# A change to a kernel

A Trainium2 kernel in Tile for eight cores. Each change is traced through the code before it is run; then its result is given, and at the end why.

## The inputs

From the reference program:

~~~python
D_MODEL = 1024
BATCH = 1
SEQ = 512
DEPTH = 1
DEC_BATCH = 1
DEC_SEQ = 512
PAST_LEN = 128
HEAD_DIM = 64
N_HEADS = 8
N_KV_HEADS = 2
GROUP = N_HEADS // N_KV_HEADS
WINDOW = 128
BLOCK = 128
NUM_BUCKETS = 32
MAX_DISTANCE = 128
F_GROUPS = 4
F_CH = 128
ATTN_W = N_HEADS * HEAD_DIM
FOUR_W = F_GROUPS * F_CH
MIX_W = ATTN_W + FOUR_W
Q_COLS = ATTN_W
KV_COLS = N_KV_HEADS * HEAD_DIM
IN_COLS = Q_COLS + 2 * KV_COLS + FOUR_W
D_FF = 2816
CONV_W = 3
EPS = 1e-5
ALPHA = (2.0 * DEPTH) ** 0.25
BETA = (8.0 * DEPTH) ** -0.25
kernel_name = "hybrid_swa_fnet_convffn_encoder"
_drawn_inputs = setup_float32
def setup_float32(seed: int = 0) -> dict:
    key = jax.random.key(0)
    ks = jax.random.split(key, 24)
    f32 = jnp.float32
    nrm = lambda k, shape, s: jax.random.normal(k, shape, f32) * s
    w_qk = nrm(ks[2], (DEPTH, D_MODEL, Q_COLS + KV_COLS), D_MODEL ** -0.5)
    w_v = nrm(ks[3], (DEPTH, D_MODEL, KV_COLS), BETA * D_MODEL ** -0.5)
    w_fin = nrm(ks[4], (DEPTH, D_MODEL, FOUR_W), D_MODEL ** -0.5)
    return {
        "x_prompt": nrm(ks[0], (BATCH, SEQ, D_MODEL), 1.0),
        "x_sample": nrm(ks[1], (DEC_BATCH, DEC_SEQ, D_MODEL), 1.0),
        "ln_in_g": 1.0 + nrm(ks[5], (D_MODEL,), 0.05),
        "ln_in_b": nrm(ks[6], (D_MODEL,), 0.02),
        "rel_table": nrm(ks[7], (NUM_BUCKETS, N_HEADS), 0.5),
        "w_in": jnp.concatenate([w_qk, w_v, w_fin], axis=-1),
        "attn_sink": nrm(ks[8], (DEPTH, N_HEADS), 0.5),
        "w_fourier": nrm(ks[9], (DEPTH, F_GROUPS, F_CH, F_CH), BETA * F_CH ** -0.5),
        "g_attn": 1.0 + nrm(ks[10], (DEPTH, ATTN_W), 0.05),
        "g_fourier": 1.0 + nrm(ks[11], (DEPTH, FOUR_W), 0.05),
        "w_o": nrm(ks[12], (DEPTH, MIX_W, D_MODEL), BETA * MIX_W ** -0.5),
        "ln1_g": 1.0 + nrm(ks[13], (DEPTH, D_MODEL), 0.05),
        "ln1_b": nrm(ks[14], (DEPTH, D_MODEL), 0.02),
        "w_up": nrm(ks[15], (DEPTH, D_MODEL, 2 * D_FF), D_MODEL ** -0.5),
        "conv_w": nrm(ks[16], (DEPTH, CONV_W, 2 * D_FF), CONV_W ** -0.5),
        "conv_b": nrm(ks[17], (DEPTH, 2 * D_FF), 0.02),
        "w_down": nrm(ks[18], (DEPTH, D_FF, D_MODEL), BETA * D_FF ** -0.5),
        "ln2_g": 1.0 + nrm(ks[19], (DEPTH, D_MODEL), 0.05),
        "ln2_b": nrm(ks[20], (DEPTH, D_MODEL), 0.02),
    }
def setup_float32(seed=0):
    import zlib
    import numpy as np
    out = dict(_drawn_inputs(seed))
    spreads = {}
    factors = {'attn_sink': 27.461,
     'g_attn': 3.241,
     'g_fourier': 3.343,
     'ln1_b': 2.73,
     'conv_b': 6.542,
     'ln2_b': 2.95}
    for name, (base, spread) in spreads.items():
        noise = np.random.default_rng([zlib.crc32(name.encode()), seed]).standard_normal(out[name].shape)
        drawn = base * np.exp(spread * noise) if base else spread * noise
        out[name] = __import__('jax').numpy.asarray(drawn.astype(out[name].dtype))
    for name, factor in factors.items():
        out[name] = (out[name] * factor).astype(out[name].dtype)
    return out
def setup_inputs():
    return {k: jnp.asarray(v).astype(jnp.bfloat16) for k, v in setup_float32(0).items()}
~~~

## The kernel

This version passes the check below.

~~~python
import contextlib
import numpy as np
import concourse.bass as bass
import concourse.tile as tile
from concourse import mybir
from concourse.libnrt import (
    PhysicalAddress,
    get_dma_mask_from_physical,
    logical_to_physical_core_id,
)
BF = mybir.dt.bfloat16
F32 = mybir.dt.float32
ACTF = mybir.ActivationFunctionType
ALU = mybir.AluOpType
ENG = mybir.EngineType
AXX = mybir.AxisListType.X
ALPHA = 2.0 ** 0.25
EPS = 1e-5
NEG = -1.0e30
NARMS = 256
CV = 24
GROUPS = [list(range(8))]
def input_shard_spec():
    four = ("core_b", "hbm")
    return {
        "rel_table": (None, four),
        "attn_sink": (None, four),
        "w_fourier": (None, four, None, None),
        "w_down": (None, four, None),
    }
def _bf16(a):
    import ml_dtypes
    return np.ascontiguousarray(a).astype(ml_dtypes.bfloat16)
def _bucket(rel):
    n = abs(rel)
    b = n if n < 8 else 8 + sum(n >= t for t in (12, 16, 23, 32, 46, 64, 91))
    return b + (16 if rel > 0 else 0)
def _constants():
    onehot = np.zeros((33, 512))
    for i in range(512):
        rel = i - 255
        if abs(rel) <= 128:
            onehot[_bucket(rel), i] = 1.0
        else:
            onehot[32, i] = 1.0
    eye = np.eye(128)
    c = np.arange(128)
    ang = 2.0 * np.pi * ((c[:, None] * c[None, :]) % 128) / 128.0
    s = np.arange(512)
    angs = 2.0 * np.pi * ((s[:, None] * s[None, :]) % 512) / 512.0
    mats = np.concatenate([eye, eye[::-1], np.cos(ang), -np.sin(ang)], axis=1)
    seq = np.concatenate([np.cos(angs), np.sin(angs)], axis=1)
    return _bf16(onehot), _bf16(mats), _bf16(seq)
def _phys(arm, rank):
    base = arm.logical - arm.logical % 8
    return logical_to_physical_core_id(base + rank, arm.node_id_4, trn_type="TRN2")
def _engines(mask, n, taken=0):
    free = [e for e in range(16) if (mask & ~taken) >> e & 1]
    return sum(1 << e for e in free[:n])
def kernel(tc, ins, outs):
    nc = tc.nc
    every = {ENG.PE, ENG.Activation, ENG.DVE, ENG.Pool, ENG.SP}
    with contextlib.ExitStack() as order:
        order.enter_context(tc.manual_schedule(engines=every))
        _body(tc, nc, ins, outs, order, every)
def _body(tc, nc, ins, outs, order, every):
    onehot_np, mats_np, seq_np = _constants()
    onehot_d = nc.inline_tensor(onehot_np, name="c_onehot")
    mats_d = nc.inline_tensor(mats_np, name="c_mats")
    seq_d = nc.inline_tensor(seq_np, name="c_seq")
    toep_d = nc.dram_tensor("toeplitz_row", [2, 512], BF)
    pid = nc.partition_id()
    r4 = pid % 4
    kvh = (pid % 4) // 2
    with (
        tc.sbuf_pool(name="const", bufs=1) as cp,
        tc.sbuf_pool(name="work", bufs=2) as wp,
        contextlib.ExitStack() as stack,
    ):
        front = contextlib.ExitStack()
        fp = front.enter_context(tc.sbuf_pool(name="front", bufs=1))
        mixa = cp.tile([128, 4, 128], BF, name="mixa")
        mixf = cp.tile([128, 4, 128], BF, name="mixf")
        x1t = [cp.tile([128, 4, 2, 128], BF, name="x1t%d" % i) for i in range(4)]
        xg = [fp.tile([128, 4, 2, 128], BF, name="xg%d" % i) for i in range(4)]
        prt = [[cp.tile([128, 512], BF, name="prt%d%d" % (q, hh)) for hh in range(2)] for q in range(3)]
        got = [[cp.tile([128, 512], BF, name="got%d%d" % (hh, q)) for q in range(1, 8)] for hh in range(2)]
        shared = [mixa[:], mixf[:]]
        shared += [t[:] for t in x1t + xg]
        shared += [t[:] for t in prt[0] + prt[1] + prt[2] + got[0] + got[1]]
        cc = stack.enter_context(tc.collective(replica_groups=GROUPS, sems=30, shared_outs=shared))
        sems = list(cc.sems)
        S_MA, S_MF = sems[:2]
        S_X1, S_IN = sems[2:6], sems[6:10]
        S_PRT = [sems[10:12], sems[12:14], sems[14:16]]
        S_GOT = [[None] + sems[16 + 7 * hh:23 + 7 * hh] for hh in range(2)]
        pools = contextlib.ExitStack()
        stack.enter_context(pools)
        pp = [pools.enter_context(tc.psum_pool(name="psa", bufs=3))]
        nbufs = {"s": 3, "t": 2, "o": 1, "m": 2}
        def ps(shape, dt=F32, tag="m"):
            if nbufs is None or len(pp) > 1:
                return pp[-1].tile(shape, dt, name="ps", tag="ps")
            return pp[0].tile(shape, dt, name="ps" + tag, tag=tag, bufs=nbufs[tag])
        HC = [slice(0, 512), slice(512, 1024)]
        x_sb = fp.tile([128, 1024], BF, name="x_sb")
        xh = fp.tile([128, 1024], BF, name="xh")
        w_in = ins["w_in"]
        wsrc = w_in[0].rearrange("(k p) c -> p k c", p=128)
        wi = [fp.tile([128, 8, 128], BF, name="wi%d" % i) for i in range(3)]
        mats = cp.tile([128, 512], BF, name="mats")
        veca = cp.tile([16, 128], BF, name="veca")
        tab = cp.tile([33, 2], BF, name="tab")
        nc.vector.memset(tab[:], NEG)
        oneh = cp.tile([33, 512], BF, name="oneh")
        nc.sync.dma_start(out=mats[:], in_=mats_d[:])
        for arm in tc.SwitchCoreId([ENG.SP], n=NARMS):
            rank = arm.logical % 8
            src = ins["x_prompt"] if rank < 4 else ins["x_sample"]
            for hh in range(2):
                nc.sync.dma_start(out=x_sb[:, HC[hh]], in_=src[0, rank % 4 * 128:(rank % 4 + 1) * 128, HC[hh]])
        nc.sync.dma_start(out=veca[0:8, :], in_=ins["ln_in_g"].rearrange("(k p) -> k p", p=128))
        nc.sync.dma_start(out=veca[8:16, :], in_=ins["ln_in_b"].rearrange("(k p) -> k p", p=128))
        nc.sync.dma_start(out=tab[0:32, :], in_=ins["rel_table"][:, :])
        nc.sync.dma_start(out=oneh[:], in_=onehot_d[:])
        for g in range(2):
            nc.sync.dma_start(out=wi[0][:, :, 64 * g:64 * g + 64], in_=wsrc[:, :, bass.ds(kvh * 64 + (512 + 128 * g), 64)])
        nc.sync.dma_start(out=wi[1][:], in_=wsrc[:, :, bass.ds(r4 * 128, 128)])
        wf = cp.tile([128, 128], BF, name="wf")
        seq = fp.tile([128, 4, 1024], BF, name="seq")
        wo = cp.tile([128, 8, 1024], BF, name="wo")
        wu = cp.tile([128, 8, 2, 704], BF, name="wu")
        wd = cp.tile([128, 6, 1024], BF, name="wd")
        vecb = cp.tile([24, 128], BF, name="vecb")
        vecc = cp.tile([44, 128], BF, name="vecc")
        osrc = ins["w_o"][0].rearrange("(k p) c -> p k c", p=128)
        usrc = ins["w_up"][0].rearrange("(k p) (s c) -> p k s c", p=128, s=2)
        dsrc = ins["w_down"][0]
        def load_up(k):
            for s in range(2):
                nc.sync.dma_start(out=wu[:, k:k + 2, s, :], in_=usrc[:, k:k + 2, s, bass.ds(r4 * 704, 704)])
        def load_late():
            small = [(slice(16, 20), ins["g_attn"][0]), (slice(20, 24), ins["g_fourier"][0]),
                     (slice(0, 8), ins["ln1_g"][0]), (slice(8, 16), ins["ln1_b"][0])]
            small = [(vecb[rows, :], v.rearrange("(k p) -> k p", p=128)) for rows, v in small]
            cw, cb = ins["conv_w"], ins["conv_b"]
            for j in range(4):
                src = cw[0, j] if j < 3 else cb[0]
                row = j * 11
                for s in range(2):
                    small.append((vecc[row + 5 * s:row + 5 * s + 5, :], src[bass.ds(r4 * 704 + 2816 * s, 640)].rearrange("(k p) -> k p", p=128)))
                small.append((
                    vecc[row + 10:row + 11, :].rearrange("o (s p) -> o s p", s=2),
                    src.rearrange("(o s c) -> o s c", o=1, s=2)[:, :, bass.ds(r4 * 704 + 640, 64)],
                ))
            def some(n):
                for _ in range(n):
                    o, i = small.pop(0)
                    nc.sync.dma_start(out=o, in_=i)
            nc.sync.dma_start(out=wi[2][:], in_=wsrc[:, :, bass.ds(r4 * 128 + 768, 128)])
            nc.sync.dma_start(out=wf[:], in_=ins["w_fourier"][0, 0])
            nc.sync.dma_start(out=seq[:], in_=seq_d.rearrange("(k p) c -> p k c", p=128))
            some(4)
            nc.sync.dma_start(out=wo[:, 4:8, :], in_=osrc[:, 4:8, :])
            some(4)
            nc.sync.dma_start(out=wo[:, 0:4, :], in_=osrc[:, 0:4, :])
            some(4)
            load_up(0)
            some(4)
            load_up(2)
        def load_up_last(gate):
            for k in (4, 6):
                for s in range(2):
                    nc.gpsimd.tensor_copy(wu[:, k, s, 0:1], gate)
            load_up(4)
            load_up(6)
        def load_down(gate):
            for k in (0, 3):
                nc.gpsimd.tensor_copy(wd[:, k, 0:1], gate)
            nc.gpsimd.tensor_copy(wd[0:64, 5, 0:1], gate[0:64, :])
            nc.sync.dma_start(out=wd[:, 0:3, :], in_=dsrc[0:384, :].rearrange("(k p) c -> p k c", p=128))
            nc.sync.dma_start(out=wd[:, 3:5, :], in_=dsrc[384:640, :].rearrange("(k p) c -> p k c", p=128))
            nc.sync.dma_start(out=wd[0:64, 5, :], in_=dsrc[640:704, :])
        bias_t = fp.tile([128, 2, 386], BF, name="bias_t")
        sinkb = cp.tile([128, 2], BF, name="sinkb")
        nc.gpsimd.dma_start(out=sinkb[:], in_=ins["attn_sink"].broadcast_to([128, 2]))
        def bcast(v, name):
            t = cp.tile([128, 1024], BF, name=name)
            nc.gpsimd.dma_start(out=t[:], in_=v.rearrange("(o c) -> o c", o=1).broadcast_to([128, 1024]))
            return t
        ident = mats[:, 0:128]
        anti = mats[:, 128:256]
        mhalf = cp.tile([128, 4], F32, name="mhalf")
        nc.vector.memset(mhalf[:], -0.5)
        ones = cp.tile([128, 1], BF, name="ones")
        nc.vector.memset(ones[:], 1.0)
        qz = fp.tile([128, 2, 512], BF, name="qz")
        nc.vector.memset(qz[64:128, 0, :], 0.0)
        nc.vector.memset(qz[0:64, 1, :], 0.0)
        gt = cp.tile([128, 6, 512], BF, name="gt")
        nc.vector.memset(gt[64:128, 5, :], 0.0)
        nc.vector.memset(wd[64:128, 5, :], 0.0)
        warm = cp.tile([128, 1], F32, name="warm")
        nc.scalar.activation(warm[:], mhalf[:, 0:1], ACTF.Exp)
        def keep_warm(n):
            junk = ps([128, 512])
            for _ in range(n):
                nc.tensor.matmul(junk[:], ident, mats[:], start=True, stop=True)
        va_ps = ps([128, 16], BF)
        nc.tensor.transpose(va_ps[:], veca[:], ident[0:16, 0:16])
        vta = cp.tile([128, 16], F32, name="vta")
        nc.scalar.copy(vta[:], va_ps[:])
        vtab = cp.tile([128, 16], BF, name="vtab")
        nc.scalar.copy(vtab[:], va_ps[:])
        def inv_sqrt(v, eps, tag, scale=1.0):
            ve = wp.tile([128, 1], F32, name="ve" + tag, tag="ve")
            nc.vector.tensor_scalar(ve[:], v, scale, eps, ALU.mult, ALU.add)
            rs = wp.tile([128, 1], F32, name="rs" + tag, tag="rs", bufs=4)
            nc.gpsimd.tensor_tensor(rs[:], ve[:], mhalf[:, 0:1], ALU.pow)
            return rs
        xo = fp.tile([128, 8, 128], BF, name="xo")
        def flip(j):
            tp = ps([128, 2, 128], BF, "stst"[j])
            for k in range(2):
                kb = 2 * j + k
                nc.tensor.transpose(tp[:, k, :], xh[:, kb * 128:(kb + 1) * 128], ident)
            (nc.vector.tensor_copy if j % 2 else nc.scalar.copy)(xo[:, 2 * j:2 * j + 2, :], tp[:])
        wig = [fp.tile([128, 8, 128], BF, name="wig%d" % i) for i in range(3)]
        pb = [cp.tile([128, 1], F32, name="pb%d" % i) for i in range(3)]
        pbq = cp.tile([128, 1], F32, name="pbq")
        def fold_bias(m):
            p = ps([128, 1])
            for k in range(8):
                nc.tensor.matmul(p[:], wi[m][:, k, :], vtab[:, 8 + k:9 + k], start=(k == 0), stop=(k == 7))
            nc.scalar.copy(pb[m][:], p[:])
            if m == 1:
                nc.scalar.mul(pbq[:], pb[1][:], 0.125)
        def fold(eng, m, k0, k1):
            g = vtab[:, k0:k1].rearrange("p (k o) -> p k o", o=1).broadcast_to([128, k1 - k0, 128])
            eng.tensor_tensor(wig[m][:, k0:k1, :], wi[m][:, k0:k1, :], g, ALU.mult)
        kk = fp.tile([128, 512], BF, name="kk")
        vv = fp.tile([128, 512], BF, name="vv")
        uT = fp.tile([128, 512], BF, name="uT")
        def proj_mm(p, m, ks):
            for k in ks:
                nc.tensor.matmul(p[:].rearrange("p (a b) -> p a b", a=4), wig[m][:, k, :], xg[k // 2][:, :, k % 2, :], start=(k == 0), stop=(k == 7))
        v2 = fp.tile([128, 4, 128], BF, name="v2")
        def v_nat():
            v_ps = ps([128, 4, 64], BF, "t")
            for b in range(4):
                nc.tensor.transpose(v_ps[:, b, :], vv[64:128, b * 128:(b + 1) * 128], mats[64:128, 64:128])
            nc.vector.tensor_copy(v2[:, :, 0:64], v_ps[:])
            nc.vector.tensor_copy(v2[:, :, 64:128], v_ps[:])
        sda = cp.tile([128, 4, 128], BF, name="sda")
        sdf = cp.tile([128, 4, 128], BF, name="sdf")
        def geo(b):
            lo = 1 if b > 0 else 129
            hi = 385 if b < 3 else 257
            c0, c1 = (129, 386) if b == 0 else ((0, 257) if b == 3 else (1, 386))
            return lo, hi, c0, c1
        un = {}
        def score(b, h):
            lo, hi, c0, c1 = geo(b)
            k0 = (b - 1) * 128
            s_ps = ps([128, 386], F32, "s")
            nc.tensor.matmul(s_ps[:, c0:c1], anti, bias_t[:, h, c0:c1], start=True, stop=False)
            nc.tensor.matmul(s_ps[:, lo:hi], qz[:, h, b * 128:(b + 1) * 128], kk[:, k0 + lo - 1:k0 + hi - 1], start=False, stop=True)
            m = wp.tile([128, 1], F32, name="m", tag="m", bufs=4)
            nc.vector.tensor_reduce(m[:], s_ps[:, c0:c1], AXX, ALU.max, negate=True)
            pr = wp.tile([128, 386], BF, name="pr", tag="pr", bufs=4)
            sm = wp.tile([128, 1], F32, name="sm", tag="sm", bufs=4)
            nc.scalar.activation(pr[:, c0:c1], s_ps[:, c0:c1], ACTF.Exp, bias=m[:], accum_out=sm[:])
            un[b, h] = pr, sm
        def soft(b, h):
            pr, sm = un[b, h]
            dg = wp.tile([128, 128], BF, name="dg", tag="dg", bufs=4)
            rc = wp.tile([128, 1], F32, name="rc", tag="rc", bufs=4)
            nc.vector.reciprocal(rc[:], sm[:])
            nc.vector.tensor_scalar(dg[:], ident, rc[:], None, ALU.mult)
            un[b, h] = pr, dg
        def turn(b):
            j0 = 1 if b == 0 else 0
            j1 = 2 if b == 3 else 3
            pt = wp.tile([128, 3, 2, 128], BF, name="pt", tag="pt")
            for h in range(2):
                pr, dg = un[b, h]
                ptp = ps([128, 3, 128], F32, "t")
                for j in range(j0, j1):
                    nc.tensor.matmul(ptp[:, j, :], pr[:, 1 + j * 128:129 + j * 128], dg[:], start=True, stop=True)
                nc.scalar.copy(pt[:, j0:j1, h, :], ptp[:, j0:j1, :])
            un[b] = pt, j0, j1
        def values(b):
            pt, j0, j1 = un[b]
            o_ps = ps([128, 256], F32, "o")
            for j in range(j0, j1):
                nc.tensor.matmul(o_ps[:], v2[:, b - 1 + j, :], pt[:, j].rearrange("p h q -> p (h q)"), start=(j == j0), stop=(j == j1 - 1))
            nc.vector.tensor_copy(sda[0:64, b, :], o_ps[0:64, 0:128])
            nc.vector.tensor_copy(sda[64:128, b, :], o_ps[64:128, 128:256])
        def to_owner(steps, dst, src, sem):
            for arm in tc.SwitchCoreId([ENG.Pool], n=NARMS):
                rank = arm.logical % 8
                me = _phys(arm, rank)
                for i in steps:
                    to = _phys(arm, rank // 4 * 4 + i)
                    cc.remote_dma(
                        dst(rank % 4), src(i), remote_sem=sem,
                        pid=PhysicalAddress.from_phys(to).pnc, routing_id=arm.pa.rid,
                        dma_engine_mask=get_dma_mask_from_physical(me, to),
                    )
        def fused(*sets):
            for arm in tc.SwitchCoreId([ENG.Pool], n=NARMS):
                rank = arm.logical % 8
                me = _phys(arm, rank)
                for dst, src, sem in sets:
                    taken, tr = 0, []
                    for j in range(4):
                        to = _phys(arm, rank // 4 * 4 + j)
                        mask = _engines(get_dma_mask_from_physical(me, to), 4, taken)
                        taken |= mask
                        pa = PhysicalAddress.from_phys(to)
                        tr.append(bass.RemoteDMATransfer(
                            dma_engine_mask=mask,
                            src=src(j),
                            dst=bass.Dst(dst(rank % 4), rid=arm.pa.rid, pnc=pa.pnc, write_sem=sem.sem),
                        ))
                    cc.remote_dma_fused(tr)
        t_ps = ps([2, 512])
        nc.tensor.matmul(t_ps[:], tab[:], oneh[:], start=True, stop=True)
        t_sb = cp.tile([2, 512], BF, name="t_sb")
        nc.scalar.copy(t_sb[:], t_ps[:])
        nc.sync.dma_start(out=toep_d[:], in_=t_sb[:])
        nc.sync.dma_start(
            out=bias_t[:, :, 1:385],
            in_=bass.AP(tensor=toep_d, offset=0, ap=[[1, 128], [512, 2], [1, 384]]),
        )
        load_late()
        keep_warm(3)
        st = wp.tile([128, 2, 6], F32, name="stx", tag="st")
        for hh in range(2):
            nc.vector.bn_stats(st[:, hh, :], x_sb[:, HC[hh]])
        mv = wp.tile([128, 2], F32, name="mvx", tag="mv", bufs=4)
        nc.vector.bn_aggr(mv[:], st[:].rearrange("p a b -> p (a b)"))
        rs = inv_sqrt(mv[:, 1:2], EPS, "x")
        for hh in range(2):
            nc.vector.tensor_scalar(xh[:, HC[hh]], x_sb[:, HC[hh]], mv[:, 0:1], rs[:], ALU.subtract, ALU.mult)
        for j in range(4):
            flip(j)
        fused(*[
            (lambda q, i=i: xg[i][:, q], lambda j, i=i: xo[:, 2 * i:2 * i + 2, :], S_IN[i])
            for i in range(4)
        ])
        for i in range(4):
            cc.wait_inc(S_IN[i], 16, acquire=[xg[i][:]])
        fold(nc.vector, 0, 0, 4)
        fold(nc.gpsimd, 0, 4, 8)
        fold(nc.vector, 1, 0, 4)
        fold(nc.vector, 1, 4, 8)
        fold_bias(0)
        fold_bias(1)
        gin_b = bcast(ins["ln_in_g"], "gin_b")
        bin_b = bcast(ins["ln_in_b"], "bin_b")
        keep_warm(6)
        fold(nc.gpsimd, 2, 0, 8)
        xown = cp.tile([128, 1024], BF, name="xown")
        nc.gpsimd.tensor_tensor(xown[:], xh[:], gin_b[:], ALU.mult)
        xr = cp.tile([128, 1024], F32, name="xr")
        nc.gpsimd.tensor_tensor(xr[:], xown[:], bin_b[:], ALU.add)
        for c in (0, 385):
            nc.vector.tensor_copy(bias_t[:, :, c:c + 1], sinkb[:].rearrange("p (h u) -> p h u", u=1))
        pkv = ps([128, 512], F32, "s")
        pq = ps([128, 512], F32, "s")
        pf = ps([128, 512])
        for k in (0, 2, 4):
            proj_mm(pkv, 0, (k, k + 1))
            proj_mm(pq, 1, (k, k + 1))
        proj_mm(pkv, 0, (6, 7))
        proj_mm(pq, 1, (6, 7))
        for c in (slice(0, 256), slice(256, 512)):
            nc.vector.tensor_scalar(kk[0:64, c], pkv[0:64, c], pb[0][0:64, :], None, ALU.add)
            nc.vector.tensor_copy(kk[64:128, c], kk[0:64, c])
        nc.vector.tensor_scalar(vv[64:128, :], pkv[64:128, :], pb[0][64:128, :], None, ALU.add)
        nc.scalar.activation(qz[0:64, 0, :], pq[0:64, :], ACTF.Identity, bias=pbq[0:64, :], scale=0.125)
        nc.scalar.activation(qz[64:128, 1, :], pq[64:128, :], ACTF.Identity, bias=pbq[64:128, :], scale=0.125)
        order.close()
        order.enter_context(tc.manual_schedule(engines={ENG.Pool, ENG.SP}))
        wc = cp.tile([128, 256], BF, name="wc")
        p1 = fp.tile([128, 4, 256], BF, name="p1")
        for b in range(4):
            for h in range(2):
                score(b, h)
                soft(b, h)
            if b == 0:
                v_nat()
            turn(b)
            values(b)
            if b == 0:
                vb_ps = ps([128, 24], BF)
                nc.tensor.transpose(vb_ps[:], vecb[:], ident[0:24, 0:24])
                vtb = cp.tile([128, 24], F32, name="vtb")
                nc.vector.tensor_copy(vtb[:], vb_ps[:])
                def scale_wo(eng, k):
                    if eng is nc.gpsimd:
                        eng.tensor_tensor(wo[:, k, :], wo[:, k, :], vtb[:, 16 + k:17 + k].broadcast_to([128, 1024]), ALU.mult)
                    else:
                        eng.tensor_scalar(wo[:, k, :], wo[:, k, :], vtb[:, 16 + k:17 + k], None, ALU.mult)
                fold_bias(2)
                proj_mm(pf, 2, range(8))
                nc.scalar.activation(uT[:], pf[:], ACTF.Identity, bias=pb[2][:])
                wc_ps = ps([128, 256])
                nc.tensor.matmul(wc_ps[:, 0:128], mats[:, 256:384], wf[:], start=True, stop=True)
                nc.tensor.matmul(wc_ps[:, 128:256], mats[:, 384:512], wf[:], start=True, stop=True)
                nc.vector.tensor_scalar(wc[:], wc_ps[:], 1.0 / 256.0, None, ALU.mult)
            if b == 1:
                for c in range(4):
                    pc = ps([128, 256])
                    nc.tensor.matmul(pc[:], uT[:, c * 128:(c + 1) * 128], wc[:], start=True, stop=True)
                    nc.scalar.copy(p1[:, c, :], pc[:])
                py = ps([128, 512])
                for c in range(4):
                    nc.tensor.matmul(py[:], p1[:, c, 0:128], seq[:, c, 0:512], start=(c == 0), stop=False)
                    nc.tensor.matmul(py[:], p1[:, c, 128:256], seq[:, c, 512:1024], start=False, stop=(c == 3))
                nc.vector.tensor_copy(sdf[:].rearrange("p a b -> p (a b)"), py[:])
                for k in (4, 5, 6):
                    scale_wo(nc.gpsimd, k)
                fused((lambda q: mixf[:, q, :], lambda j: sdf[:, j, :], S_MF))
        vc_ps = ps([128, 44], BF)
        nc.tensor.transpose(vc_ps[:], vecc[:], ident[0:44, 0:44])
        vtc = cp.tile([128, 44], F32, name="vtc")
        nc.vector.tensor_copy(vtc[:], vc_ps[:])
        for k in (7, 0, 1, 2, 3):
            scale_wo(nc.vector, k)
        keep_warm(6)
        order.close()
        tc.no_sync_barrier()
        order.enter_context(tc.manual_schedule(engines=every))
        cc.wait_inc(S_MF, 16, acquire=[mixf[:]])
        to_owner(range(4), lambda q: mixa[:, q, :], lambda j: sda[:, j, :], S_MA)
        cc.wait_inc(S_MA, 64, acquire=[mixa[:]])
        pools.close()
        pp.append(stack.enter_context(tc.psum_pool(name="psb", bufs=8, reuse_waits="tile")))
        def rms(mix, after=None):
            sq = wp.tile([128, 4, 128], BF, name="sq", tag="sq")
            nc.scalar.activation(sq[:], mix[:], ACTF.Square)
            if after:
                after(sq[:, 0, 0:1])
            ss = ps([128, 1])
            for q in range(4):
                nc.tensor.matmul(ss[:], sq[:, q, :], ones[:], start=(q == 0), stop=(q == 3))
            rr = inv_sqrt(ss[:], ALPHA * ALPHA * EPS, "r", ALPHA * ALPHA / 512.0)
            return rr
        def wo_mm(mix, s, hh):
            o_ps = ps([128, 512])
            for q in range(4):
                nc.tensor.matmul(o_ps[:], mix[:, q, :], wo[:, 4 * s + q, hh * 512:(hh + 1) * 512], start=(q == 0), stop=(q == 3))
            return o_ps
        z = cp.tile([128, 1024], F32, name="z")
        rf = rms(mixf)
        of = [wo_mm(mixf, 1, hh) for hh in range(2)]
        for hh in range(2):
            nc.vector.scalar_tensor_tensor(xr[:, HC[hh]], of[hh][:], rf[:], xr[:, HC[hh]], ALU.mult, ALU.add)
        ra = rms(mixa, load_up_last)
        oa = [wo_mm(mixa, 0, hh) for hh in range(2)]
        keep_warm(8)
        st = wp.tile([128, 2, 6], F32, name="stl1", tag="st")
        for hh in range(2):
            nc.vector.scalar_tensor_tensor(z[:, HC[hh]], oa[hh][:], ra[:], xr[:, HC[hh]], ALU.mult, ALU.add)
            nc.vector.bn_stats(st[:, hh, :], z[:, HC[hh]])
        def ln_rest(st, eps, tag, meanwhile=None):
            mv = wp.tile([128, 2], F32, name="mv" + tag, tag="mv", bufs=4)
            nc.vector.bn_aggr(mv[:], st[:].rearrange("p a b -> p (a b)"))
            rs = inv_sqrt(mv[:, 1:2], eps, tag)
            if meanwhile:
                meanwhile(mv)
            nm = wp.tile([128, 1], F32, name="nm" + tag, tag="nm")
            nc.vector.scalar_tensor_tensor(nm[:], mv[:, 0:1], -1.0, rs[:], ALU.mult, ALU.mult)
            return rs, nm, mv
        rs, nm, mv = ln_rest(st, EPS / (ALPHA * ALPHA), "l1")
        x1h = cp.tile([128, 1024], BF, name="x1h")
        x1o = cp.tile([128, 8, 128], BF, name="x1o")
        nc.vector.tensor_scalar(x1h[:, HC[0]], z[:, HC[0]], rs[:], nm[:], ALU.mult, ALU.add)
        nc.scalar.activation(x1h[:, HC[1]], z[:, HC[1]], ACTF.Identity, bias=nm[:], scale=rs[:])
        for hh in range(2):
            tps = [ps([128, 2, 128], BF), ps([128, 2, 128], BF)]
            for k in range(4):
                kb = hh * 4 + k
                nc.tensor.transpose(tps[k % 2][:, k // 2, :], x1h[:, kb * 128:(kb + 1) * 128], ident)
            for k in range(4):
                kb = hh * 4 + k
                g, bb = vtb[:, kb:kb + 1], vtb[:, 8 + kb:9 + kb]
                if k % 2:
                    nc.scalar.activation(x1o[:, kb, :], tps[1][:, k // 2, :], ACTF.Identity, bias=bb, scale=g)
                else:
                    nc.vector.tensor_scalar(x1o[:, kb, :], tps[0][:, k // 2, :], g, bb, ALU.mult, ALU.add)
        nc.scalar.activation(warm[:], mhalf[:, 0:1], ACTF.Gelu)
        fused(*[
            (lambda q, i=i: x1t[i][:, q], lambda j, i=i: x1o[:, 2 * i:2 * i + 2, :], S_X1[i])
            for i in range(4)
        ])
        for i in range(4):
            cc.wait_inc(S_X1[i], 16, acquire=[x1t[i][:]])
        load_down(x1t[3][:, 0, 0, 0:1])
        keep_warm(6)
        wl = cp.tile([128, 8, 2, 64], BF, name="wl")
        nc.vector.tensor_copy(wl[:], wu[:, :, :, 640:704])
        g1_b = bcast(ins["ln1_g"][0], "g1_b")
        b1_b = bcast(ins["ln1_b"][0], "b1_b")
        g2_b = bcast(ins["ln2_g"][0], "g2_b")
        b2_b = bcast(ins["ln2_b"][0], "b2_b")
        xr1 = cp.tile([128, 1024], BF, name="xr1")
        xr1f = cp.tile([128, 1024], F32, name="xr1f")
        nc.gpsimd.tensor_tensor(xr1f[:], x1h[:], g1_b[:], ALU.mult)
        nc.gpsimd.tensor_tensor(xr1f[:], xr1f[:], b1_b[:], ALU.add)
        nc.gpsimd.tensor_scalar(xr1[:], xr1f[:], ALPHA, None, ALU.mult)
        front.close()
        bp = stack.enter_context(tc.sbuf_pool(name="back", bufs=1, reuse_waits="tile"))
        def cvec(j, t):
            c = j * 11 + t
            return vtc[:, c:c + 1]
        def up_mm(h, t, k):
            if t == 10:
                w = wl[:, k, :, :].rearrange("p s c -> p (s c)")
            else:
                w = wu[:, k, t // 5, (t % 5) * 128:(t % 5 + 1) * 128]
            nc.tensor.matmul(h[:].rearrange("p (a b) -> p a b", a=4), w, x1t[k // 2][:, :, k % 2, :], start=(k == 0), stop=(k == 7))
        order = [10, 0, 5, 1, 6, 2, 7, 3, 8, 4, 9]
        hps = {t: ps([128, 512]) for t in order[:3]}
        for k in (0, 2, 4):
            for t in order[:3]:
                up_mm(hps[t], t, k)
                up_mm(hps[t], t, k + 1)
        gas, cvs = {}, {}
        def gelu(t):
            n = 64 if t == 10 else 128
            gas[t] = wp.tile([128, 512], BF, name="ga", tag="ga", bufs=3)
            nc.scalar.activation(gas[t][0:n, :], cvs[t][0:n, :], ACTF.Gelu)
        def mult(t):
            if t == 10:
                nc.vector.tensor_tensor(gt[0:64, 5, :], gas[10][0:64, :], cvs[10][64:128, :], ALU.mult)
            else:
                nc.vector.tensor_tensor(gt[:, t - 5, :], gas[t - 5][:], cvs[t][:], ALU.mult)
        prev = None
        for n, t in enumerate(order):
            if t not in hps:
                hps[t] = ps([128, 512])
            h = hps[t]
            for k in range(6 if n < 3 else 0, 8):
                up_mm(h, t, k)
            cv = wp.tile([128, 512], F32, name="cv", tag="cv", bufs=4)
            nc.scalar.activation(cv[:], h[:], ACTF.Identity, bias=cvec(3, t), scale=cvec(1, t))
            if prev is not None and (prev < 5 or prev == 10):
                gelu(prev)
            nc.vector.scalar_tensor_tensor(cv[:, 1:512], h[:, 0:511], cvec(0, t), cv[:, 1:512], ALU.mult, ALU.add)
            if prev is not None and prev >= 5:
                mult(prev)
            if 5 <= t < 10:
                cu = wp.tile([128, 512], BF, name="cu", tag="cu", bufs=3)
                nc.vector.scalar_tensor_tensor(cu[:, 0:511], h[:, 1:512], cvec(2, t), cv[:, 0:511], ALU.mult, ALU.add)
                nc.vector.tensor_copy(cu[:, 511:512], cv[:, 511:512])
                cvs[t] = cu
            else:
                nc.vector.scalar_tensor_tensor(cv[:, 0:511], h[:, 1:512], cvec(2, t), cv[:, 0:511], ALU.mult, ALU.add)
                cvs[t] = cv
            prev = t
        mult(9)
        part = bp.tile([128, 3, 1024], BF, name="part")
        rank_pe = nc.tensor.partition_id()
        def down(d_ps, i, hh, ks, stop=4):
            blk = ((rank_pe + (1 + i)) % 4) * 128
            for k in ks:
                nc.tensor.matmul(d_ps[:], gt[:, k, bass.ds(blk, 128)], wd[:, k, HC[hh]], start=(k == 5), stop=(k == stop))
        d0 = [ps([128, 512]) for _ in range(2)]
        for hh in range(2):
            down(d0[hh], 0, hh, (5, 0, 1, 2, 3))
        for i in range(3):
            for hh in range(2):
                d_ps = d0[hh] if i == 0 else ps([128, 512])
                down(d_ps, i, hh, (4,) if i == 0 else (5, 0, 1, 2, 3, 4))
                if hh:
                    nc.scalar.copy(part[:, i, HC[1]], d_ps[:])
                else:
                    nc.vector.tensor_copy(part[:, i, HC[0]], d_ps[:])
        for arm in tc.SwitchCoreId([ENG.Pool], n=NARMS):
            rank = arm.logical % 8
            me = _phys(arm, rank)
            for i in range(3):
                to = _phys(arm, rank // 4 * 4 + (rank + 1 + i) % 4)
                for hh in range(2):
                    cc.remote_dma(
                        prt[i][hh][:], part[:, i, HC[hh]], remote_sem=S_PRT[i][hh],
                        pid=PhysicalAddress.from_phys(to).pnc, routing_id=arm.pa.rid,
                        dma_engine_mask=get_dma_mask_from_physical(me, to),
                    )
        for i in range(3):
            for hh in range(2):
                cc.wait_inc(S_PRT[i][hh], 16, acquire=[prt[i][hh][:]])
        y = [bp.tile([128, 512], BF, name="y%d" % hh) for hh in range(2)]
        yh = [bp.tile([128, 512], (F32, BF)[hh], name="yh%d" % hh) for hh in range(2)]
        rest = bp.tile([128, 1024], F32, name="rest")
        restb = bp.tile([128, 1024], BF, name="restb")
        for hh in range(2):
            nc.vector.tensor_tensor(rest[:, HC[hh]], xr1[:, HC[hh]], prt[0][hh][:], ALU.add)
        for hh in range(2):
            nc.vector.tensor_tensor(rest[:, HC[hh]], rest[:, HC[hh]], prt[1][hh][:], ALU.add)
        for hh in range(2):
            nc.vector.tensor_tensor(restb[:, HC[hh]], rest[:, HC[hh]], prt[2][hh][:], ALU.add)
        y_ps = [ps([128, 512]) for _ in range(2)]
        st = wp.tile([128, 2, 6], F32, name="stl2", tag="st")
        for hh in range(2):
            down(y_ps[hh], 3, hh, (5, 0, 1, 2, 3, 4), stop=None)
            nc.tensor.matmul(y_ps[hh][:], ident, restb[:, HC[hh]], start=False, stop=True)
            nc.vector.bn_stats(st[:, hh, :], y_ps[hh][:])
        rs, nm, mv = ln_rest(st, EPS, "l2", lambda mv: nc.vector.scalar_tensor_tensor(
            yh[0][:], y_ps[0][:], mv[:, 0:1], g2_b[:, HC[0]], ALU.subtract, ALU.mult))
        nc.scalar.activation(yh[1][:], y_ps[1][:], ACTF.Identity, bias=nm[:], scale=rs[:])
        nc.vector.scalar_tensor_tensor(y[0][:], yh[0][:], rs[:], b2_b[:, HC[0]], ALU.mult, ALU.add)
        nc.vector.tensor_tensor(yh[1][:], yh[1][:], g2_b[:, HC[1]], ALU.mult)
        nc.vector.tensor_tensor(y[1][:], yh[1][:], b2_b[:, HC[1]], ALU.add)
        for arm in tc.SwitchCoreId([ENG.Pool, ENG.SP, ENG.Activation], n=NARMS):
            rank = arm.logical % 8
            me = _phys(arm, rank)
            to = _phys(arm, 0)
            if rank:
                for hh in range(2):
                    cc.remote_dma(
                        got[hh][rank - 1][:], y[hh][:], remote_sem=S_GOT[hh][rank],
                        pid=PhysicalAddress.from_phys(to).pnc, routing_id=arm.pa.rid,
                        dma_engine_mask=_engines(get_dma_mask_from_physical(me, to), 8),
                    )
            else:
                cc.wait_entry_barrier(synchronizes=[g[:] for g in got[0] + got[1]])
                for hh in range(2):
                    nc.sync.dma_start(out=outs[0][0, 0:128, HC[hh]], in_=y[hh][:])
                    for q in (1, 4, 2, 5, 3, 6, 7):
                        cc.wait_inc(S_GOT[hh][q], 8, acquire=[got[hh][q - 1][:]])
                        eng = nc.sync if q < 4 else nc.scalar
                        eng.dma_start(out=outs[q // 4][0, (q % 4) * 128:(q % 4 + 1) * 128, HC[hh]], in_=got[hh][q - 1][:])
~~~

## The check

Each version is built for the chip and then run in the instruction-level simulator with its race detector on. The run must end, and the outputs must be finite and agree with the reference within bounds. A version can fail by a data race, a semaphore race, a deadlock, NaN or inf, wrong values, a read of memory that it has not written, or a refusal by the build. The simulator fills memory that was never written with NaN and refuses most reads of bytes that still belong to an earlier tile. Tile gives a tile its slot at its first write; tiles of one tag take their slots in the order in which the code first writes them, while other ready work may be reordered; a deadlock over slots is found when the kernel is built. The race detector takes semaphore waits and drains, with what follows from them, as order. Queue order serves between TensorE's matmuls and transposes, except in the row-tile case below; on another engine it does not order a compute instruction's write after an earlier compute instruction's read, whatever the distance. It also counts as data races, when nothing orders them, two engines on one PSUM bank and 32-partition quadrant, reads included; two matmuls from different row tiles of one tiling mode into one bank and quadrant; and two Pool instructions in which different Q7 cores both read or both write the same 16 partitions, the cores being counted from each operand's start partition. A wait on an engine's compute instruction covers its earlier compute instructions. Most reads of SBUF or PSUM bytes last written under another tensor's name are refused, padding included.

## Change 1, to the kernel above

~~~diff
--- before.py
+++ after.py
@@ -113,19 +113,19 @@
         tab = cp.tile([33, 2], BF, name="tab")
         nc.vector.memset(tab[:], NEG)
         oneh = cp.tile([33, 512], BF, name="oneh")
-        nc.sync.dma_start(out=mats[:], in_=mats_d[:])
         for arm in tc.SwitchCoreId([ENG.SP], n=NARMS):
             rank = arm.logical % 8
             src = ins["x_prompt"] if rank < 4 else ins["x_sample"]
             for hh in range(2):
                 nc.sync.dma_start(out=x_sb[:, HC[hh]], in_=src[0, rank % 4 * 128:(rank % 4 + 1) * 128, HC[hh]])
+        nc.sync.dma_start(out=mats[:], in_=mats_d[:])
         nc.sync.dma_start(out=veca[0:8, :], in_=ins["ln_in_g"].rearrange("(k p) -> k p", p=128))
         nc.sync.dma_start(out=veca[8:16, :], in_=ins["ln_in_b"].rearrange("(k p) -> k p", p=128))
-        nc.sync.dma_start(out=tab[0:32, :], in_=ins["rel_table"][:, :])
-        nc.sync.dma_start(out=oneh[:], in_=onehot_d[:])
         for g in range(2):
             nc.sync.dma_start(out=wi[0][:, :, 64 * g:64 * g + 64], in_=wsrc[:, :, bass.ds(kvh * 64 + (512 + 128 * g), 64)])
         nc.sync.dma_start(out=wi[1][:], in_=wsrc[:, :, bass.ds(r4 * 128, 128)])
+        nc.sync.dma_start(out=tab[0:32, :], in_=ins["rel_table"][:, :])
+        nc.sync.dma_start(out=oneh[:], in_=onehot_d[:])
         wf = cp.tile([128, 128], BF, name="wf")
         seq = fp.tile([128, 4, 1024], BF, name="seq")
         wo = cp.tile([128, 8, 1024], BF, name="wo")
@@ -167,13 +167,12 @@
             some(4)
             load_up(0)
             some(4)
-            load_up(2)
-        def load_up_last(gate):
-            for k in (4, 6):
+        def load_up_last():
+            for k in (2, 4, 6):
                 for s in range(2):
-                    nc.gpsimd.tensor_copy(wu[:, k, s, 0:1], gate)
-            load_up(4)
-            load_up(6)
+                    nc.gpsimd.memset(wu[:, k, s, 0:1], 0.0)
+            for k in (2, 4, 6):
+                load_up(k)
         def load_down(gate):
             for k in (0, 3):
                 nc.gpsimd.tensor_copy(wd[:, k, 0:1], gate)
@@ -217,6 +216,10 @@
             nc.vector.tensor_scalar(ve[:], v, scale, eps, ALU.mult, ALU.add)
             rs = wp.tile([128, 1], F32, name="rs" + tag, tag="rs", bufs=4)
             nc.gpsimd.tensor_tensor(rs[:], ve[:], mhalf[:, 0:1], ALU.pow)
+            return rs
+        def root(v, eps, tag):
+            rs = wp.tile([128, 1], F32, name="rs" + tag, tag="rs", bufs=4)
+            nc.gpsimd.tensor_scalar(rs[:], v, eps, -0.5, ALU.add, ALU.pow)
             return rs
         xo = fp.tile([128, 8, 128], BF, name="xo")
         def flip(j):
@@ -324,6 +327,17 @@
                             dst=bass.Dst(dst(rank % 4), rid=arm.pa.rid, pnc=pa.pnc, write_sem=sem.sem),
                         ))
                     cc.remote_dma_fused(tr)
+        keep_warm(4)
+        st = wp.tile([128, 2, 6], F32, name="stx", tag="st")
+        for hh in range(2):
+            nc.vector.bn_stats(st[:, hh, :], x_sb[:, HC[hh]])
+        mv = wp.tile([128, 2], F32, name="mvx", tag="mv", bufs=4)
+        nc.vector.bn_aggr(mv[:], st[:].rearrange("p a b -> p (a b)"))
+        rs = root(mv[:, 1:2], EPS, "x")
+        for hh in range(2):
+            nc.vector.tensor_scalar(xh[:, HC[hh]], x_sb[:, HC[hh]], mv[:, 0:1], rs[:], ALU.subtract, ALU.mult)
+        for j in range(4):
+            flip(j)
         t_ps = ps([2, 512])
         nc.tensor.matmul(t_ps[:], tab[:], oneh[:], start=True, stop=True)
         t_sb = cp.tile([2, 512], BF, name="t_sb")
@@ -334,17 +348,6 @@
             in_=bass.AP(tensor=toep_d, offset=0, ap=[[1, 128], [512, 2], [1, 384]]),
         )
         load_late()
-        keep_warm(3)
-        st = wp.tile([128, 2, 6], F32, name="stx", tag="st")
-        for hh in range(2):
-            nc.vector.bn_stats(st[:, hh, :], x_sb[:, HC[hh]])
-        mv = wp.tile([128, 2], F32, name="mvx", tag="mv", bufs=4)
-        nc.vector.bn_aggr(mv[:], st[:].rearrange("p a b -> p (a b)"))
-        rs = inv_sqrt(mv[:, 1:2], EPS, "x")
-        for hh in range(2):
-            nc.vector.tensor_scalar(xh[:, HC[hh]], x_sb[:, HC[hh]], mv[:, 0:1], rs[:], ALU.subtract, ALU.mult)
-        for j in range(4):
-            flip(j)
         fused(*[
             (lambda q, i=i: xg[i][:, q], lambda j, i=i: xo[:, 2 * i:2 * i + 2, :], S_IN[i])
             for i in range(4)
@@ -359,7 +362,7 @@
         fold_bias(1)
         gin_b = bcast(ins["ln_in_g"], "gin_b")
         bin_b = bcast(ins["ln_in_b"], "bin_b")
-        keep_warm(6)
+        keep_warm(5)
         fold(nc.gpsimd, 2, 0, 8)
         xown = cp.tile([128, 1024], BF, name="xown")
         nc.gpsimd.tensor_tensor(xown[:], xh[:], gin_b[:], ALU.mult)
@@ -390,10 +393,6 @@
                 score(b, h)
                 soft(b, h)
             if b == 0:
-                v_nat()
-            turn(b)
-            values(b)
-            if b == 0:
                 vb_ps = ps([128, 24], BF)
                 nc.tensor.transpose(vb_ps[:], vecb[:], ident[0:24, 0:24])
                 vtb = cp.tile([128, 24], F32, name="vtb")
@@ -410,6 +409,7 @@
                 nc.tensor.matmul(wc_ps[:, 0:128], mats[:, 256:384], wf[:], start=True, stop=True)
                 nc.tensor.matmul(wc_ps[:, 128:256], mats[:, 384:512], wf[:], start=True, stop=True)
                 nc.vector.tensor_scalar(wc[:], wc_ps[:], 1.0 / 256.0, None, ALU.mult)
+                v_nat()
             if b == 1:
                 for c in range(4):
                     pc = ps([128, 256])
@@ -420,9 +420,12 @@
                     nc.tensor.matmul(py[:], p1[:, c, 0:128], seq[:, c, 0:512], start=(c == 0), stop=False)
                     nc.tensor.matmul(py[:], p1[:, c, 128:256], seq[:, c, 512:1024], start=False, stop=(c == 3))
                 nc.vector.tensor_copy(sdf[:].rearrange("p a b -> p (a b)"), py[:])
-                for k in (4, 5, 6):
+                for k in (4, 5):
                     scale_wo(nc.gpsimd, k)
                 fused((lambda q: mixf[:, q, :], lambda j: sdf[:, j, :], S_MF))
+                scale_wo(nc.gpsimd, 6)
+            turn(b)
+            values(b)
         vc_ps = ps([128, 44], BF)
         nc.tensor.transpose(vc_ps[:], vecc[:], ident[0:44, 0:44])
         vtc = cp.tile([128, 44], F32, name="vtc")
@@ -435,14 +438,13 @@
         order.enter_context(tc.manual_schedule(engines=every))
         cc.wait_inc(S_MF, 16, acquire=[mixf[:]])
         to_owner(range(4), lambda q: mixa[:, q, :], lambda j: sda[:, j, :], S_MA)
+        load_up_last()
         cc.wait_inc(S_MA, 64, acquire=[mixa[:]])
         pools.close()
         pp.append(stack.enter_context(tc.psum_pool(name="psb", bufs=8, reuse_waits="tile")))
-        def rms(mix, after=None):
+        def rms(mix):
             sq = wp.tile([128, 4, 128], BF, name="sq", tag="sq")
             nc.scalar.activation(sq[:], mix[:], ACTF.Square)
-            if after:
-                after(sq[:, 0, 0:1])
             ss = ps([128, 1])
             for q in range(4):
                 nc.tensor.matmul(ss[:], sq[:, q, :], ones[:], start=(q == 0), stop=(q == 3))
@@ -455,10 +457,11 @@
             return o_ps
         z = cp.tile([128, 1024], F32, name="z")
         rf = rms(mixf)
-        of = [wo_mm(mixf, 1, hh) for hh in range(2)]
-        for hh in range(2):
-            nc.vector.scalar_tensor_tensor(xr[:, HC[hh]], of[hh][:], rf[:], xr[:, HC[hh]], ALU.mult, ALU.add)
-        ra = rms(mixa, load_up_last)
+        for hh in range(2):
+            of = wo_mm(mixf, 1, hh)
+            nc.vector.scalar_tensor_tensor(xr[:, HC[hh]], of[:], rf[:], xr[:, HC[hh]], ALU.mult, ALU.add)
+            if hh == 0:
+                ra = rms(mixa)
         oa = [wo_mm(mixa, 0, hh) for hh in range(2)]
         keep_warm(8)
         st = wp.tile([128, 2, 6], F32, name="stl1", tag="st")
@@ -468,17 +471,21 @@
         def ln_rest(st, eps, tag, meanwhile=None):
             mv = wp.tile([128, 2], F32, name="mv" + tag, tag="mv", bufs=4)
             nc.vector.bn_aggr(mv[:], st[:].rearrange("p a b -> p (a b)"))
-            rs = inv_sqrt(mv[:, 1:2], eps, tag)
+            rs = root(mv[:, 1:2], eps, tag)
             if meanwhile:
                 meanwhile(mv)
             nm = wp.tile([128, 1], F32, name="nm" + tag, tag="nm")
-            nc.vector.scalar_tensor_tensor(nm[:], mv[:, 0:1], -1.0, rs[:], ALU.mult, ALU.mult)
+            nc.gpsimd.tensor_scalar(nm[:], mv[:, 0:1], rs[:], -1.0, ALU.mult, ALU.mult)
             return rs, nm, mv
         rs, nm, mv = ln_rest(st, EPS / (ALPHA * ALPHA), "l1")
         x1h = cp.tile([128, 1024], BF, name="x1h")
         x1o = cp.tile([128, 8, 128], BF, name="x1o")
-        nc.vector.tensor_scalar(x1h[:, HC[0]], z[:, HC[0]], rs[:], nm[:], ALU.mult, ALU.add)
-        nc.scalar.activation(x1h[:, HC[1]], z[:, HC[1]], ACTF.Identity, bias=nm[:], scale=rs[:])
+        for j in range(4):
+            c = slice(256 * j, 256 * j + 256)
+            if j < 2:
+                nc.vector.tensor_scalar(x1h[:, c], z[:, c], mv[:, 0:1], rs[:], ALU.subtract, ALU.mult)
+            else:
+                nc.scalar.activation(x1h[:, c], z[:, c], ACTF.Identity, bias=nm[:], scale=rs[:])
         for hh in range(2):
             tps = [ps([128, 2, 128], BF), ps([128, 2, 128], BF)]
             for k in range(4):
~~~

### Trace

1. Hunks in order.
- The SP loads are reordered: x_sb, mats, veca, wi[0], wi[1], tab, oneh.
- `load_up(2)` leaves `load_late`. `load_up_last` takes no gate, memsets wu at k = 2, 4, 6 on Pool, then loads.
- New `root` is one Pool tensor_scalar (tag rs).
- The x statistics, xh and the flips (tags s, t) move above t_ps (tag m). keep_warm goes 3→4, and later 6→5.
- In the loop, v_nat moves to the end of the b==0 block, and turn and values move after the b==0 and b==1 blocks. `scale_wo(nc.gpsimd, 6)` moves after `fused`.
- `load_up_last()` follows to_owner. rms loses `after`.
- The of matmuls interleave with rms(mixa).
- ln_rest uses root, and nm moves to Pool. x1h is written in four 256-column pieces.

2. SP order. t_sb now depends on x through ACT order: flips 0 and 2 copy on ACT before `nc.scalar.copy(t_sb[:], t_ps[:])`. Can SP stall in a cycle? The toep_d store waits for t_sb. That needs ACT past the flips, PE past the transposes, DVE past xh, and Pool past root. The SP transfers these need (x_sb, mats, veca, tab, oneh) are all issued before the toep_d store. Of compute and ordinary DMAs, Pool has only the sinkb DMA before root. No edge returns to a later SP item, so there is no cycle.

3. Tag memory at the front. Tag m: va_ps, junk, t_ps, then two fold_bias tiles and another junk, on 2 slots. Each earlier tile is finished by its ACT copy or by its last matmul, earlier in the code. Tag s: flips 0 and 2, then pkv takes the third slot and pq reuses flip 0's after its ACT copy. Tag t: flips 1 and 3 fill two slots, and v_ps comes later. With every engine in manual order, each release stands ahead of its taker.

4. root legality. `nc.gpsimd.tensor_scalar(rs[:], v, eps, -0.5, ALU.add, ALU.pow)` gets mv[:, 1:2], SBUF fp32 [128,1], so Pool touches no PSUM. Does any root call pass PSUM? The three calls (x, l1, l2) all pass mv. The PSUM source `ss` still goes through inv_sqrt, whose first instruction is on DVE. The value is (var+eps)^-0.5, as before.

5. nm on Pool: `nc.gpsimd.tensor_scalar(nm[:], mv[:, 0:1], rs[:], -1.0, ALU.mult, ALU.mult)` = -mean·rs. It reads rs from the Pool instruction before it. The Trainium skill's GPSIMD page warns that consecutive Pool instructions do not synchronise different cores. Here every operand starts at partition 0 and spans 128, so core k reads only what core k wrote; the tracked read-after-write also gets its wait. Tags rs and mv have 4 slots. rs receives x, r, r, l1, l2, so l2 is the fifth and reuses x's, whose xh readers finished long before. mv has three tiles.

6. x1h: j=0 is columns 0:256, j=1 256:512 on DVE with (z-mean)·rs; j=2, 3 cover 512:1024 on ACT with z·rs+nm. The 1024 columns are covered once, and the values equal the old ones up to rounding. The transposes of block kb read 128 columns inside one piece, and PE waits on its writer.

7. Weights. `small` holds 4 + 4·3 = 16 entries and `some(4)` still runs four times, so vecb and vecc are fully loaded. load_up(0) writes k 0, 1; load_up_last writes 2..3, 4..5, 6..7. All eight k are written before wl and up_mm read them. Does the memset survive as zeros? Memsets write wu[:, k, s, 0:1] for six places, then the DMA into wu[:, k:k+2, s, :] overwrites the same bytes in program order. This Pool→SP write-after-write is on a pool tile, so Tile emits a semaphore wait. bf16 memset in SBUF is legal on Pool. The memsets read nothing, so the lost gate removes only a delay.

8. Could the new Pool position hang across cores? The Pool sequence is wait S_MF, send sda, six memsets, wait S_MA. The sends precede the S_MA wait on every core, and the memsets wait for no peer. S_MA still expects 4 senders × 16 = 64; S_MF, S_X1 and S_IN keep their counts.

9. Loop, b=0. s: two score tiles of three. m: vb_ps, fold_bias p, pf (first written here, though created earlier), wc_ps. vb_ps frees after vtb, p after pb[2], pf after uT. The order inside m is the old order, and two slots suffice. t: v_ps, then two ptp. v_nat writes v2 before values(0) reads it, and vv was written before the loop.
- b=1: two scores, four pc, py, fused, then turn(1). pr and dg hold b=1's two tiles, with at most b=0's two still draining, out of 4.
- b=2 and b=3 are unchanged. un[b, h] is filled by soft before each turn.
No tile of tags s, t, o or m waits on a later tile of its own tag.

10. Pool in b=1: scale_wo 4, 5, then fused waiting on sdf, then scale_wo 6. sdf needs py, p1, uT and seq; its Pool dependency, fold of wig[2], is already queued earlier. wo[:, 6] is scaled before wo_mm(mixf, ...) by a tracked dependency. Each k of 0..7 is scaled exactly once: 4, 5, 6 on Pool and 7, 0..3 on DVE. fused only reads sdf, which turn and values never write.

11. psb section. PE order: ss(f), o0, ss(a), o1, oa0, oa1. DVE order: ve(f), stt 0, ve(a), stt 1. Pool's pow(f) precedes pow(a). Is stt 0 blocked by mixa? No, it stands ahead of ve(a). stt 1 waits behind mixa's arrival, and the arrival needs only sends already issued. There are eight one-bank slots; each of, ss and oa tile has its own live bank, so PE writes and DVE reads do not share one. rf is held in rs slot 2 and ra in slot 3, both alive through their readers. `of` being rebound changes only the Python name; the read of of[:] is recorded before it.

12. Weighing: the riskiest new access is the SP load of wu over the ungated Pool memsets, closed by the tracked dependency on one tile. Next is Pool's immediate read of rs, closed by matching partitions and its wait. Slots, counts and values close as well. The forecast is a pass; the remaining doubt is the builder accepting pow as the second operation of a Pool tensor_scalar.

Verdict before the run: it passes the check (chance of passing: 87 in 100).

### Result

The version was refused by the build.

~~~text
AssertionError: tensor_scalar on nc.gpsimd: op0=add and op1=pow must each be one of bypass, add, subtract, mult, max, min, is_equal, is_gt, is_ge, is_le, is_lt, the Pool engine's TENSOR_SCALAR op set (neuron-cc: NCC_IXCG966 "Instruction engine check failed (Pool)"; a bit-vector op pair is a Vector-engine-only form there, NCC_IBIR766). not_equal and the bit-vector ops run on nc.vector.tensor_scalar; divide, pow, mod and abs_max on neither engine's tensor_scalar
~~~

## Trying a fix

The message says that `tensor_scalar` on `nc.gpsimd` got op0=add and op1=pow, and that pow is not in Pool's set. The one line with that pair is in the new `root`: `nc.gpsimd.tensor_scalar(rs[:], v, eps, -0.5, ALU.add, ALU.pow)`. Its first call, for the x statistics, stops the build; the calls for l1 and l2 would meet the same line. Step 12 left this as a doubt. Moving the line to `nc.vector` is no cure, since the message bars pow there too. A repair that stays with pow has to keep the add, take pow through the Pool `tensor_tensor` with `mhalf` that `inv_sqrt` already uses, and keep the work off DVE. The other new Pool `tensor_scalar`, for `nm`, uses mult twice, which the set allows.

~~~diff
--- before.py
+++ after.py
@@ -220,5 +220,6 @@
         def root(v, eps, tag):
             rs = wp.tile([128, 1], F32, name="rs" + tag, tag="rs", bufs=4)
-            nc.gpsimd.tensor_scalar(rs[:], v, eps, -0.5, ALU.add, ALU.pow)
+            nc.gpsimd.tensor_scalar(rs[:], v, eps, None, ALU.add)
+            nc.gpsimd.tensor_tensor(rs[:], rs[:], mhalf[:, 0:1], ALU.pow)
             return rs
         xo = fp.tile([128, 8, 128], BF, name="xo")
~~~

Both Pool forms already stand in the passing kernel: a one-operation `tensor_scalar`, and `tensor_tensor` with pow, with `xr1f` as an in-place precedent. No tile is added, so the slot counts of tag rs stay. The new read after write and write after write on `rs` are tracked, and both start at partition 0. The value stays (var+eps)^-0.5. What remains is a second fault that the build error hid, in the moved loop or the ungated loads, which a recount did not find. Chance of passing: 88 in 100.

The patched version passed the check.

The run confirms that the builder accepts the add and the pow as two Pool instructions and that no second fault shows; the patched version was not run on a chip. The patch cures the fault. It gives up only the single-instruction form of `root`, at the cost of one more Pool instruction per call. Calling `inv_sqrt` at both places is another mend, but it puts the add back on DVE. Keeping the work off DVE is thus an aim of the change, not something that a repair has to do, as the text before the patch puts it. No hunk was tested alone.

## Why change 1 failed

The deciding rule is the builder's, and the message supplies it: each of the two operations of a Pool tensor_scalar is checked against that form's own set, so one operation outside it is enough for a refusal.

Before the change these lines were protected by the split in `inv_sqrt`. The add ran in a tensor_scalar on DVE, and `pow` ran on Pool only as a tensor_tensor with `mhalf` as a tensor operand.

On a chip. The build refuses this version, so no program exists and nothing reaches a chip.

The trace in hindsight. Step 4 went wrong. Under "root legality" it quoted `ALU.add, ALU.pow`, then tested only the memory space, the PSUM question and the algebra. It took for granted that an operation Pool accepts in tensor_tensor is also accepted as op1 of tensor_scalar. Step 12 named that doubt and still forecast a pass.

The printed hint was in the helper just above. `inv_sqrt` spends a DVE tensor_scalar, a separate `ve` tile and a constant tile `mhalf` of -0.5 on what, for the calls with `scale` at 1.0, is one add and one pow, as many operations as one tensor_scalar takes. In the printed passing kernel `pow` appears only in that tensor_tensor. That hint raises the question; the operation set itself is a builder rule that the message supplies.

Step 8 is also false in its mechanism. It lists "wait S_MF" and "wait S_MA" as items of the Pool sequence. By default `cc.wait_inc` executes nothing and holds no engine; later accesses to `mixf` and `mixa` wait. Its finding of no hang there stands, and the patched version, which keeps that order, passed.

To carry over. When a change fuses two instructions into one on another engine or in another form, check every operation against that form's own operation set on that engine. Acceptance of `pow` in Pool's tensor_tensor does not carry over to Pool's tensor_scalar.
